# A change to a kernel

A Trainium2 kernel in raw Bass. Each change is traced through the code before it is run; then its result is given, and at the end why.

## The inputs

From the reference program:

~~~python
D_MODEL = 1024
BATCH = 1
SEQ = 512
DEPTH = 2
N_MIXERS = 2
EXPAND = 2
D_INNER = EXPAND * D_MODEL
HEAD_SIZE = 64
N_HEADS = D_INNER // HEAD_SIZE
LORA_DECAY = 64
LORA_A = 64
LORA_V = 32
N_LERP = 6
CONV_WIDTH = 3
N_RWKV = (DEPTH + 1) // 2
N_CONV = DEPTH // 2
RMS_EPS = 1e-6
GN_EPS = 64e-5
L2_EPS = 1e-12
DEPTH_2 = 1
CHUNK = 64
Q_BLOCK = 128
MIX = D_MODEL
W_LRU = MIX // 2
LRU_BLOCKS = 8
LRU_BW = W_LRU // LRU_BLOCKS
LRU_C = 8.0
CONV_A = 4
SB_HEADS = 4
SB_DH = MIX // 4 // SB_HEADS
SB_W = SB_HEADS * SB_DH
DF_HEADS = 4
DF_DV = MIX // 4 // DF_HEADS
DF_DQK = DF_DV // 2
DF_W = DF_HEADS * DF_DV
D_FF = ((8 * D_MODEL // 3 + 255) // 256) * 256
CONV_FF = 3
EPS = 1e-6
IN_SIZES = [W_LRU, W_LRU, SB_W, SB_W, SB_W, DF_W, DF_W, DF_W]
P_IN = sum(IN_SIZES)
_drawn_inputs = setup_inputs
def setup_inputs(seed=0):
    out = dict(first_inputs(seed))
    for name, value in second_inputs(seed + 1).items():
        if name != "x":
            out[name + "_2"] = value
    return out
def setup_inputs(seed=0):
    import zlib
    import numpy as np
    out = dict(_drawn_inputs(seed))
    spreads = {}
    factors = {'a_w1': 3.423,
     'a_w2': 3.43,
     'a_lnw': 3.863,
     'a_lnb': 3.524,
     'norm1_g_2': 3.2,
     'conv_a_b_2': 8.134,
     'b_rgate_2': 34.947,
     'b_igate_2': 32.836,
     'lam_k1_2': 8.0,
     'subln_g_2': 27.882,
     'norm2_g_2': 11.216,
     'conv_ff_b_2': 23.057,
     'final_g_2': 22.881}
    for name, (base, spread) in spreads.items():
        noise = np.random.default_rng([zlib.crc32(name.encode()), seed]).standard_normal(out[name].shape)
        drawn = base * np.exp(spread * noise) if base else spread * noise
        out[name] = __import__('jax').numpy.asarray(drawn.astype(out[name].dtype))
    for name, factor in factors.items():
        out[name] = (out[name] * factor).astype(out[name].dtype)
    return out
~~~

## The kernel

This version passes the check below. Parts that the changes do not touch are left out, as marked.

~~~python
from contextlib import ExitStack
import numpy as np
import concourse.bass as bass
from concourse import mybir
ALU = mybir.AluOpType
ACT = mybir.ActivationFunctionType
AX_X = mybir.AxisListType.X
F32 = mybir.dt.float32
F32R = mybir.dt.float32r
P = 128
T = 512
D = 1024
# ... lines 13 to 15 left out
HD = 64
NCH = T // HD
TB = T // P
# ... lines 19 to 24 left out
FC = DFF // P
# ... lines 26 to 37 left out
          ("subln_g_2", P),
          ("norm2_g_2", D), ("conv_ff_w_2", 6 * DFF), ("conv_ff_b_2", 2 * DFF), ("final_g_2", D)]
PCOL = {}
_at = 0
for _name, _len in PARAMS:
    PCOL[_name] = _at
    _at += _len // P
NPAR = _at
CONSTS = [("ident", P), ("head_sum", P), ("head_mean", P), ("row_mean", P), ("center", P), ("score_mask", 2 * HD),
          ("level_first", HD), ("level_mask", 5 * HD), ("scan_keep", T), ("eye", HD),
          ("minus_after", P), ("minus_all", P), ("before", P)]
CCOL = {}
_at = 0
for _name, _len in CONSTS:
    CCOL[_name] = _at
    _at += _len
NCON = _at
def constants():
    c = np.zeros((P, NCON), np.float32)
    i, j = np.meshgrid(np.arange(P), np.arange(P), indexing="ij")
    same = (i // HD) == (j // HD)
    def put(name, a):
        c[:, CCOL[name]:CCOL[name] + a.shape[1]] = a
    put("ident", i == j)
    put("head_sum", same)
    put("head_mean", same / HD)
    put("row_mean", np.full((P, P), 1.0 / D))
    put("center", 1.0 * (i == j) - same / HD)
# ... lines 66 to 72 stand in the diff
    put("minus_after", -1.0 * (i > j))
    put("minus_all", -np.ones((P, P)))
    put("before", i < j)
    return c
def distances():
    d = np.zeros((P, DIST[-1]), np.float32)
    for b in range(TB):
        t, s = np.meshgrid(b * P + np.arange(P), np.arange((b + 1) * P), indexing="ij")
        d[:, DIST[b]:DIST[b + 1]] = np.where(s // HD <= t // HD, np.abs(t - s), FAR)
    return d
def need(eng, sem, n):
    if isinstance(n, int) and n <= 0:
        return
    eng.wait_ge(sem, n)
def apart(eng):
    eng.nop(nofuse=True)
class Sems:
    def __init__(self, nc, ctx, phase):
        self.nc, self.ctx, self.phase, self.have = nc, ctx, phase, {}
        ctx.callback(self.clear)
    def __call__(self, name):
        if name not in self.have:
            self.have[name] = self.ctx.enter_context(self.nc.semaphore(f"{self.phase}_{name}"))
        return self.have[name]
    def clear(self):
        numbers = sorted(s.num for s in self.have.values())
        first = 0
        for n in range(1, len(numbers) + 1):
# ... lines 101 to 113 left out
def norm_factor(act, S, tag, bank, rstd, eps):
    act.activation(rstd, bank, ACT.Ln, bias=eps).then_inc(S(tag + "_ln"), 1)
    act.wait_ge(S(tag + "_ln"), 1)
    act.activation(rstd, rstd, ACT.Exp, scale=-0.5).then_inc(S(tag + "_rstd"), 1)
def program(nc, ins, out):
    with ExitStack() as top:
        def sbt(ctx, name, shape, dt=F32, side="left"):
            return ctx.enter_context(nc.sbuf_tensor(name, shape, dt, side=side))
        def pair(ctx, name, chunks, side="left"):
            return [sbt(ctx, name + part, [P, chunks, T], F32R, side) for part in ("_hi", "_lo")]
        psum = top.enter_context(nc.psum_tensor("bank", [P, 8, T], F32))
        bank = [psum[:, i, :] for i in range(8)]
# ... lines 126 to 129 left out
        C = {n: con[:, CCOL[n]:CCOL[n] + k] for n, k in CONSTS}
        V = {n: par[:, PCOL[n]:PCOL[n] + k // P] for n, k in PARAMS}
        K = dict(con_at=con_at, nc=nc, ins=ins, out=out, bank=bank, psum=psum, C=C, V=V, eps=eps, con=con, par=par, sbt=sbt, pair=pair)
        with ExitStack() as right:
# ... lines 134 to 143 left out
            with ExitStack() as left:
                K["lerp"] = {n: pair(left, f"lerp_{n}", DC) for n in "kv"}
                K["r_all"] = nc.dram_tensor("r_all", (IC, P, T), F32).ap()
# ... lines 147 to 150 left out
def lerp_phase(K):
    nc, ins, bank, C, V = (K[n] for n in ("nc", "ins", "bank", "C", "V"))
# ... lines 153 to 155 left out
    with ExitStack() as ctx:
        S = Sems(nc, ctx, "lerp")
# ... lines 158 to 224 left out
        def _(act):
# ... lines 226 to 232 left out
            def split(n):
                act.wait_ge(S(f"w{n % RING}"), 16 * (n // RING) + 16)
                need(act, S("g_mm"), n - RING + 1)
                act.activation(w_hi[:, n % RING, :], raw[:, n % RING, :], ACT.Copy).then_inc(S("whi"), 1)
            def hi(e):
# ... lines 238 to 241 left out
                act.activation(pairs[name][0][:, j, :], full[:, e % 2, :], ACT.Copy).then_inc(S("lerp_hi"), 1)
            def kept(n, j):
# ... lines 244 to 249 left out
                act.activation(to, h[:, j, :], ACT.Copy, scale=rest[:, n, j:j + 1]).then_inc(S("own" if n == 0 else "own_w"), 1)
# ... lines 251 to 264 left out
            for n in range(N):
# ... lines 266 to 274 left out
                if n == 6:
                    act.wait_ge(S("hid_mm"), 2)
                    act.activation(hidden[LORA:P, :], bank[1][LORA:P, :], ACT.Copy).then_inc(S("hid"), 1)
                if n < IC:
                    need(act, S("gate"), n - 1)
                    act.activation(thg[:, n % 2, :], bank[2 + n % JOBS][:, :], ACT.Tanh, scale=0.5).then_inc(S("thg"), 1)
# ... lines 281 to 283 left out
                else:
# ... lines 285 to 289 left out
                    act.activation(thg[:, c % 2, :], bank[2 + n % JOBS][:, :], ACT.Copy).then_inc(S("r_out"), 1)
# ... lines 291 to 294 left out
        def _(pe):
            pe.wait_ge(S("row_mean"), 16)
            pe.wait_ge(S("norm_sum"), DC - 1)
            pe.matmul(bank[0][:, :], C["row_mean"], total, start=True, stop=True).then_inc(S("norm_mean"), 1)
# ... lines 299 to 426 left out
def rwkv_phase(K):
    nc, ins, bank, psum, C, V = (K[n] for n in ("nc", "ins", "bank", "psum", "C", "V"))
# ... lines 429 to 431 left out
    with ExitStack() as ctx:
        S = Sems(nc, ctx, "mix")
# ... lines 434 to 453 left out
        LA = sbt(ctx, "LA", [P, 2, TB, 2, HD])
        MK = sbt(ctx, "MK", [P, 2, TB, 2, HD])
        XK = sbt(ctx, "XK", [P, TB, 2, P])
        NTG = sbt(ctx, "NTG", [P, TB, 2, P])
        tok = {n: sbt(ctx, f"{n}_tok", [P, TB, P]) for n in ("kd", "be", "v")}
        inv, low, invT = (sbt(ctx, n, [P, 2, TB, HD]) for n in ("inv", "low", "invT"))
        swapT = sbt(ctx, "swapT", [P, TB, HD])
        rh, rh_at = placed("rh")
        phi = sbt(ctx, "phi", [P, NCH, HD])
        st = sbt(ctx, "st", [P, NCH, HD])
        yc = sbt(ctx, "yc", [P, T])
        yv, yv_at = placed("yv")
        halves = {"nsq": (nn, over_("nn_hi", cum_at, T), over_("nn_lo", nn_at, T)),
                  "ysq": (yv, over_("yv_hi", rh_at, T), over_("yv_lo", yv_at, T)),
                  "bon": (kraw, over_("bon_hi", vT_at, T), over_("bon_lo", kraw_at, T))}
        sums_at = K["con_at"] + 4 * CCOL["head_sum"]
        head_sum, head_mean = (over_("exact_" + n, sums_at + 4 * P * k, P) for k, n in enumerate(("sum", "mean")))
        K["head_mean"] = head_mean
        chan = lambda n, i: mixpar[:, n, i:i + 1]
        block = ctx.enter_context(nc.Block())
        GK, GV = bank[0:2]
        half = T // 2
        YS = [bank[2 + j][:, 0:half] for j in range(2)]
        STATE = [bank[3 - j][:, half:T] for j in range(2)]
        ROT = bank[4:6]
        X = bank[6:8]
        chunks = lambda ap: ap.rearrange("p (n t) -> p n t", t=HD)
        over = lambda ap, n: ap.rearrange("p (o k) -> p o k", o=1).broadcast_to([ap.shape[0], n, ap.shape[1]])
        pairs = lambda ap: ap.rearrange("p (b t) -> p b t", t=2 * HD)
# ... lines 483 to 488 stand in the diff
        def run(step):
            def loop(eng):
                for c in range(IC):
                    step(c)
            return loop
        def cols(n):
            return slice(n * HD, (n + 1) * HD)
        def more(c):
            return not (isinstance(c, int) and c >= IC - 2)
        @block.sync
        def _(sp):
            def load(c, p=None):
                need(sp, S("wlo_k"), c)
                sp.dma_start(raw["k"][:, :], ins["w_k"][c]).then_inc(S("w_k"), 16)
                need(sp, S("lora_mm"), 2 * c)
                sp.dma_start(lora[:, :], ins["lora2"][c]).then_inc(S("w_lora"), 16)
                need(sp, S("wlo_v"), 2 * c)
                sp.dma_start(raw["v"][:, :], ins["w_v"][c]).then_inc(S("w_v"), 16)
                need(sp, S("rt"), c)
                need(sp, S("bon"), c)
                sp.dma_start(rraw[:, :], K["r_all"][c]).then_inc(S("r_in"), 16)
            load(0)
            load(1)
            with sp.Fori(2, IC) as c:
                load(c)
            sp.wait_ge(S("k_mm"), IC)
            for g in range(LOADED):
# ... lines 516 to 518 left out
        def _(pool):
            def halved(sem, n):
                whole, hi, lo = halves[sem]
                pool.wait_ge(S(sem), n + 1)
                apart(pool)
                pool.tensor_scalar(hi[:, :], whole[:, :], 1.0, 0.0, ALU.mult, ALU.add).then_inc(S(sem + "_hi"), 1)
                pool.wait_ge(S(sem + "_hi"), n + 1)
                apart(pool)
# ... lines 527 to 541 left out
            def prepare(n, p):
                pool.wait_ge(S("tanh_w"), n + 1)
                apart(pool)
# ... lines 545 to 549 left out
                apart(pool)
                pool.tensor_scalar(kp[:, :], tha[:, :], chan(n, 2), chan(n, 3), ALU.mult, ALU.add)\
                    .then_inc(S("kfac"), 1)
            def rate(n):
                pool.wait_ge(S("kfac"), n + 1)
                apart(pool)
                pool.tensor_scalar(tha[:, :], tha[:, :], 0.5, 0.5, ALU.mult, ALU.add).then_inc(S("a"), 1)
            def chunk_ends(n, p):
                pool.wait_ge(S("exp"), 2 * n + 1)
                need(pool, S("st"), 7 * (n - 1))
                apart(pool)
                pool.tensor_scalar(ends[:, p, :].rearrange("p (n t) -> p n t", t=1), decays[:, :, HD:HD + 1], 1.0, 0.0,
                                   ALU.mult, ALU.add).then_inc(S("ends"), 1)
            def key_weights(n):
                pool.wait_ge(S("w_k"), 16 * n + 16)
                pool.wait_ge(S("k_mm"), n)
                pool.tensor_scalar(wts["k"][0][:, :], raw["k"][:, :], 1.0, 0.0, ALU.mult, ALU.add)\
                    .then_inc(S("whi_k"), 1)
            def finished(c, p):
                pool.wait_ge(S("yrs"), c + 1)
                apart(pool)
                pool.tensor_tensor(yc[:, :], yc[:, :], yv[:, :], ALU.mult).then_inc(S("yn"), 1)
                pool.wait_ge(S("yn"), c + 1)
                apart(pool)
                pool.tensor_scalar(yc[:, :], yc[:, :], chan(c, 6), chan(c, 7), ALU.mult, ALU.add).then_inc(S("affine"), 1)
                pool.wait_ge(S("affine"), c + 1)
                pool.wait_ge(S("bonus"), c + 1)
                apart(pool)
                pool.tensor_tensor(yc[:, :], yc[:, :], bonus[:, p, :], ALU.add).then_inc(S("plus"), 1)
# ... lines 579 to 587 stand in the diff
                if last:
                    pool.wait_ge(S("inv0"), 2 * IC)
                    out_halves(range(10))
                if c > 0:
                    halved("ysq", c - 1)
                if not last:
                    rate(c + 1)
                if more(c):
                    key_weights(c + 2)
                if not last:
                    read_halves(c + 1)
                    chunk_ends(c + 1, 1 - q)
                    if c > 0:
                        finished(c - 1, 1 - q)
            pool.memset(decays[:, :, 0:1], 1.0).then_inc(S("ones"), 1)
            key_halves(0)
            prepare(0, 0)
            rate(0)
            read_halves(0)
            chunk_ends(0, 0)
            run(step)(pool)
            out_halves(range(10, IC - 1))
            halved("ysq", IC - 1)
        @block.scalar
        def _(act):
            def tanh_decay(n, q):
                act.wait_ge(S("lora_mm"), 2 * n + 1)
                need(act, S("cum"), n)
                act.activation(ld[:, :], GV[:, :], ACT.Tanh, bias=chan(n, 0), scale=0.5).then_inc(S("tanh_w"), 1)
            def tanh_rate(n, q):
                act.wait_ge(S("lora_mm"), 2 * n + 2)
                need(act, S("bet"), n)
                act.activation(tha[:, :], GK[:, :], ACT.Tanh, bias=chan(n, 1), scale=0.5)\
                    .then_inc(S("tanh_a"), 1)
            def exps(n):
# ... lines 623 to 628 left out
                act.activation(cum[:, :], cum[:, :], ACT.Exp, scale=-1.0).then_inc(S("exp"), 1)
            def keys(n, q):
                act.wait_ge(S("k_mm"), n + 1)
                need(act, S("kap"), n)
                act.activation(kk[:, :], GK[:, :], ACT.Copy, scale=chan(n, 4)).then_inc(S("kk0"), 1)
                need(act, S("kp"), n)
                need(act, S("bsum_mm"), n)
                act.activation(kraw[:, :], GK[:, :], ACT.Copy).then_inc(S("kraw"), 1)
# ... lines 637 to 639 left out
            def values(n):
                act.wait_ge(S("v_mm"), n + 1)
                need(act, S("bonus"), n)
                need(act, S("turn_mm"), 4 * (n - 1) + 2)
                act.activation(vT[:, :], GV[:, :], ACT.Copy).then_inc(S("vT"), 1)
            def split(n, name):
                act.wait_ge(S("w_" + name), 16 * n + 16)
                need(act, S(name + "_mm"), n)
                act.activation(wts[name][0][:, :], raw[name][:, :], ACT.Copy).then_inc(S("whi_" + name), 1)
            def key_log(n):
                act.wait_ge(S("nclamp"), n + 1)
                act.activation(nn[:, :], nn[:, :], ACT.Ln, scale=float(2 ** 20)).then_inc(S("nln"), 1)
            def key_root(n):
                act.wait_ge(S("nln"), n + 1)
                act.activation(nn[:, :], nn[:, :], ACT.Exp, scale=-0.5, bias=eps[:, 2:3]).then_inc(S("nrs"), 1)
            def output_log(c):
                act.wait_ge(S("var_mm"), c + 1)
                act.activation(yv[:, :], ROT[0][:, :], ACT.Ln, bias=eps[:, 1:2]).then_inc(S("yln"), 1)
            def output_root(c):
                act.wait_ge(S("yln"), c + 1)
                act.activation(yv[:, :], yv[:, :], ACT.Exp, scale=-0.5).then_inc(S("yrs"), 1)
            def turned(c, k):
                act.wait_ge(S("turn_mm"), 4 * c + k + 1)
                if k == 0:
                    src = ROT[0][:, :].rearrange("p (b h k) -> p b h k", h=2, k=HD)
                    for j in range(2):
                        act.activation(XK[rows[1 - j], :, 1, 0:HD], src[rows[j], :, 1, :], ACT.Copy, scale=-1.0)
                    act.activation(XK[:, :, 0, 0:HD], src[:, :, 0, :], ACT.Copy, scale=-1.0).then_inc(S("turned"), 1)
                else:
# ... lines 669 to 674 stand in the diff
                elif lv < LV:
                    act.wait_ge(S("up"), (LV - 1) * c + lv)
                else:
                    act.wait_ge(S("inv"), inv_count(c, LV))
                for j in range(2):
                    act.activation(swapT[rows[1 - j], :, :], invT[rows[j], 1, :, :], ACT.Copy).then_inc(S("swap"), 1)
            def outputs(c):
                act.wait_ge(S("y_mm"), c + 1)
                need(act, S("gated"), c)
                y_banks = psum[:, 2:4, 0:half].rearrange("p j (b t) -> p b j t", t=HD)
                act.activation(parity(yc[:, :]), y_banks, ACT.Copy).then_inc(S("y"), 1)
                act.activation(parity(yv[:, :]), y_banks, ACT.Square).then_inc(S("ysq"), 1)
            def out_split(g):
                act.wait_ge(D(f"w{g % RAW}"), 16 * (g // RAW) + 16)
                need(act, D("used"), g - RING + 1)
                act.activation(out_hi[:, g % RING, :], out_raw[:, g % RAW, :], ACT.Copy).then_inc(D("whi"), 1)
            def y_whole(*ks):
                for k in ks:
                    act.wait_ge(S("gated"), k + 1)
                    act.activation(y[0][:, k, :], gate[:, k, :], ACT.Copy).then_inc(D("y1_hi"), 1)
            def step(c, p=None):
                last = isinstance(c, int) and c == IC - 1
                first = isinstance(c, int) and c == 0
# ... lines 698 to 703 stand in the diff
                turned(c, 0)
                swapped(c, 1)
                swapped(c, 2)
                turned(c, 1)
                if not last:
                    keys(c + 1, 1 - q)
                else:
                    out_split(2)
                swapped(c, 3)
                turned(c, 2)
                if not last:
                    tanh_decay(c + 1, 1 - q)
                    tanh_rate(c + 1, 1 - q)
                turned(c, 3)
                if last:
                    out_split(3)
                if not first:
                    outputs(c - 1)
                swapped(c, 4)
                act.wait_ge(S("mv_mm"), c + 1)
                for h, from_ in enumerate((ROT[1], GV)):
                    act.activation(XK[:, :, h, HD:P], thin(from_[:, 0:half]), ACT.Copy).then_inc(S("mv"), 1)
                act.preload_act_table_set("natural_log")
                if not last:
                    key_log(c + 1)
                swapped(c, LV)
                if not first:
# ... lines 731 to 734 left out
                for h in range(2):
                    act.activation(NTG[:, :, h, :], X[h][:, :].rearrange("p (b t) -> p b t", t=P), ACT.Copy)\
# ... lines 737 to 755 left out
            for n, exact in (("head_sum", head_sum), ("head_mean", head_mean)):
                act.activation(exact[:, :], C[n], ACT.Copy).then_inc(S("exact"), 1)
            split(0, "k")
            split(0, "v")
            keys(0, 0)
# ... lines 761 to 774 left out
        def _(pe):
# ... lines 776 to 811 left out
                over_heads("ysq", c, ROT[0], head_mean).then_inc(S("var_mm"), 1)
            def key_sums(n):
                pe.wait_ge(S("tanh_a"), n + 1)
                over_heads("nsq", n, GK, head_sum).then_inc(S("nn_mm"), 1)
            def bonus_sums(n):
                pe.wait_ge(S("nclamp"), n + 1)
                over_heads("bon", n, GK, head_sum).then_inc(S("bsum_mm"), 1)
            def scores(lhs, out, q):
                for b in range(TB):
                    for k, src in enumerate((kap[:, :], rt[:, q, :])):
                        for h in range(2):
                            for j in range(2):
                                tk = cols(2 * b + j)
                                m = pe.matmul(out[h][rows[j], cols(2 * b + k)], lhs[rows[h], tk], src[rows[h], tk],
                                              start=True, stop=True)
                return m
            def turn(c, k):
                if k < 2:
                    pe.wait_ge(S("mk"), 2 * c + k + 1)
                else:
                    pe.wait_ge(S("turned"), 4 * c + k - 1)
                src = (kap, vT, bet, kd)[k]
                for b in range(TB):
                    tk = slice(b * P, (b + 1) * P)
                    if k == 1:
                        m = pe.matmul(ROT[k % 2][:, tk], src[:, tk], C["center"], start=True, stop=True)
                    else:
                        m = pe.transpose(ROT[k % 2][:, tk], src[:, tk], C["ident"])
# ... lines 840 to 845 stand in the diff
                        for j in range(2):
                            m = pe.matmul(X[h][rows[j ^ h], cols(b)], LA[rows[j], h, b, 0, :], inv[rows[j], h, b, :],
                                          start=True, stop=True)
                m.then_inc(S("low_mm"), 1)
            def up_products(c, lv):
                pe.wait_ge(S("low"), LV * c + lv + 1)
                pe.wait_ge(S("swap"), 2 * ((LV + 1) * c + lv + 1))
                apart(pe)
                for b in range(TB):
                    for h in range(2):
                        for j in range(2):
                            right = invT[rows[j], 0, b, :] if h == 0 else swapT[rows[1 - j], b, :]
                            m = pe.matmul(X[h][rows[j], cols(TB + b)], low[rows[j ^ h], h, b, :], right,
                                          start=True, stop=True)
                m.then_inc(S("up_mm"), 1)
            def mixed_values(c):
                if c < IC - 1:
                    pe.wait_ge(S("tanh_w"), c + 2)
                else:
                    pe.wait_ge(S("vT"), c + 1)
                pe.wait_ge(S("turned"), 4 * c + 4)
                apart(pe)
                for b in range(TB):
                    for h in range(2):
                        for j in range(2):
                            m = pe.matmul((ROT[1], GV)[h][rows[j ^ h], cols(b)], MK[rows[j], h, b, 0, :],
                                          tok["v"][rows[j], b, rows[h]], start=True, stop=True)
                m.then_inc(S("mv_mm"), 1)
            def chain(c, i):
                b, j = divmod(i, 2)
                pe.wait_ge(S("st"), 7 * c + i)
                apart(pe)
# ... lines 878 to 882 left out
                if i == 1:
                    pe.wait_ge(S("rh"), c + 1)
                    apart(pe)
# ... lines 886 to 916 left out
                        yield from projected(0, k, whole=False)
                for k in range(IC - 2):
                    yield from projected(1, k)
                for k in (IC - 2, IC - 1):
                    for n in range(2):
                        yield from projected(n, k)
            project = projection()
            def step(c, p=None):
                q = c % 2 if p is None else p
                last = isinstance(c, int) and c == IC - 1
                first = isinstance(c, int) and c == 0
                keys = iter(()) if last else dense(c + 1, "k", GK)
                values = iter(()) if last else dense(c + 1, "v", GV)
                def fill(some, k, late=0):
                    for _ in range(late if last else k):
                        next(project if last else some, None)
                def states(i):
                    if not first:
                        chain(c - 1, i)
                pe.wait_ge(S("bet"), c + 1)
                pe.wait_ge(S("kap"), c + 1)
                pe.wait_ge(S("rt"), c + 1)
                need(pe, S("tkg"), 2 * c)
                apart(pe)
                scores(bet, X, q).then_inc(S("la_mm"), 1)
                pe.wait_ge(S("kd"), c + 1)
                need(pe, S("phi"), 2 * c)
# ... lines 944 to 964 stand in the diff
                up_products(c, 2)
                states(6)
                turn(c, 2)
                if not last:
                    low_rank(c + 1)
                else:
                    fill(keys, 0, 3)
                low_products(c, 3)
                states(7)
                turn(c, 3)
                fill(keys, 0, 3)
                up_products(c, 3)
                if not last:
                    key_sums(c + 1)
                else:
                    fill(keys, 0, 3)
                mixed_values(c)
                low_products(c, 4)
                need(pe, S("ysq"), c)
                apart(pe)
                for i in range(NCH):
                    b, j = divmod(i, 2)
                    for h in range(2):
                        pe.matmul(YS[j][rows[h], cols(b)], tok["v"][rows[j], b, rows[h]], MK[rows[j], h, b, 1, :],
                                  start=(b == 0), stop=False, skip_group_check=True)
                fill(values, 2)
                up_products(c, 4)
                fill(keys, 0, 3)
                if not first:
                    variances(c - 1)
                fill(values, 6, 3)
                pe.wait_ge(S("mv"), 2 * c + 2)
                pe.wait_ge(S("inv"), inv_count(c, LV))
                pe.wait_ge(S("swap"), 2 * (LV + 1) * (c + 1))
                apart(pe)
                for b in range(TB):
                    for h in range(2):
                        for j in range(2):
                            left = invT[rows[j], 0, b, :] if h == 0 else swapT[rows[1 - j], b, :]
                            m = pe.matmul(X[h][rows[j], b * P:(b + 1) * P], left, XK[rows[j ^ h], b, h, :],
                                          start=True, stop=True)
# ... lines 1006 to 1011 stand in the diff
                for i in range(1, NCH - 1):
                    b, j = divmod(i, 2)
                    for h in range(2):
                        pe.matmul(ROT[j][rows[h], cols(TB + b)], NTG[rows[j], b, h, 0:HD],
                                  tok["be"][rows[j], b, rows[h]], start=True, stop=True)
                for i in range(NCH):
                    b, j = divmod(i, 2)
                    for h in range(2):
                        m = pe.matmul(ROT[j][rows[h], cols(b)], NTG[rows[j], b, h, 0:HD], LA[rows[j], h, b, 1, :],
                                      start=True, stop=True)
                m.then_inc(S("phi_mm"), 1)
                for i in range(NCH):
                    b, j = divmod(i, 2)
                    for h in range(2):
                        m = pe.matmul(YS[j][rows[h], cols(b)], NTG[rows[j], b, h, HD:P], LA[rows[j], h, b, 1, :],
                                      start=False, stop=False, skip_group_check=True)
                m.then_inc(S("y_own"), 1)
                if not last:
                    bonus_sums(c + 1)
                fill(values, 24, 3)
                pe.wait_ge(S("y_own"), c + 1)
                apart(pe)
                for i in range(NCH - 1):
                    b, j = divmod(i, 2)
                    for h in range(2):
                        pe.matmul(STATE[j][rows[h], cols(b)], tok["kd"][rows[j], b, rows[h]],
                                  tok["v"][rows[j], b, rows[h]], start=False, stop=False, skip_group_check=True)
# ... lines 1039 to 1057 left out
        def _(dve):
            def decay(n):
                dve.wait_ge(S("ld"), n + 1)
                need(dve, S("bet"), n)
                dve.tensor_tensor_scan(cum[:, :], C["scan_keep"], ld[:, :], 0.0, ALU.mult, ALU.add)\
# ... lines 1063 to 1123 left out
            def masked(dst, src, sem):
                dve.tensor_tensor(dst.rearrange("p b k t -> p b (k t)"), pairs(src), over(C["score_mask"], TB),
                                  ALU.mult).then_inc(S(sem), 1)
# ... lines 1127 to 1131 left out
            both = lambda t: t.rearrange("p h b k -> p (h b) k")
            def out_split(g, parts=(0, 1)):
                dve.wait_ge(D("whi"), g + 1)
                if g == 2:
                    dve.wait_ge(S("v_mm"), IC)
                at = slice(parts[0] * DC * P // 2, (parts[-1] + 1) * DC * P // 2)
                low = split_lo(dve, out_lo[:, g % RING, at], out_raw[:, g % RAW, at], out_hi[:, g % RING, at])
                if 1 in parts:
                    low.then_inc(D("wlo"), 1)
            def step(c, p=None):
                q = c % 2 if p is None else p
                last = isinstance(c, int) and c == IC - 1
                first = isinstance(c, int) and c == 0
                def states(i):
                    if not first:
                        state(c - 1, 1 - q, i)
                def masked_low(lv):
                    dve.wait_ge(S("low_mm"), LV * c + lv + 1)
                    dve.tensor_tensor(low[:, :, :, :], heads(0), over2(C["level_mask"][:, lv * HD:(lv + 1) * HD]),
                                      ALU.mult).then_inc(S("low"), 1)
                def added(lv):
                    dve.wait_ge(S("up_mm"), LV * c + lv + 1)
                    up = dve.tensor_tensor(invT[:, :, :, :], invT[:, :, :, :], heads(half), ALU.add)
                    if lv < LV - 1:
                        up.then_inc(S("up"), 1)
                        dve.wait_ge(S("up"), (LV - 1) * c + lv + 1)
                        dve.transpose(both(inv[:, :, :, :]), both(invT[:, :, :, :])).then_inc(S("inv"), 1)
# ... lines 1159 to 1169 stand in the diff
                dve.wait_ge(S("inv0"), 2 * c + 2)
                dve.transpose(both(inv[:, :, :, :]), both(invT[:, :, :, :])).then_inc(S("inv"), 1)
                dve.wait_ge(S("mk_mm"), c + 1)
                masked(MK[:, 0], ROT[0][:, :], "mk")
                masked_low(0)
                states(2)
                masked(MK[:, 1], ROT[1][:, :], "mk")
                if last:
                    out_split(1, (0,))
                added(0)
                states(3)
                masked_low(1)
                states(4)
                if not last:
                    split(c + 1, "v", 0, 2)
                else:
                    out_split(1, (1,))
                added(1)
                states(5)
                masked_low(2)
                states(6)
                if not last:
                    split(c + 1, "v", 1, 2)
                else:
                    out_split(2, (0,))
                added(2)
                states(7)
# ... lines 1197 to 1219 left out
                for j in range(2):
                    at = slice(2, 7, 2) if j == 0 else slice(1, 6, 2)
                    dve.tensor_tensor(phi[:, at, :], thin(ROT[j][:, half:T])[:, 1 - j:4 - j, :], over(C["eye"], 3),
                                      ALU.add).then_inc(S("phi"), 1)
                dve.tensor_tensor(parity(rh[:, :]), psum[:, 4:6, 0:half].rearrange("p j (b t) -> p b j t", t=HD),
# ... lines 1225 to 1258 left out
def inv_count(c, lv):
    return LVL * c + lv + 1
def dense_phase(K):
    nc, ins, out, bank, psum, C, V, sbt, gate, eps = (K[n] for n in ("nc", "ins", "out", "bank", "psum", "C", "V",
# ... lines 1263 to 1266 left out
    SB_SCALE, DF_SCALE = 64 ** -0.5, 32 ** -0.5
# ... lines 1268 to 1309 left out
    with ExitStack() as ctx:
        S = K["dense"]
# ... lines 1312 to 1315 left out
        def over(name, at, chunk, chunks, dt=F32R):
            return nc.alloc_sbuf_tensor_at(name, [P, chunks, T], dt, offset=at + 4 * T * chunk)
# ... lines 1318 to 1334 left out
        h = [over("h_hi", zone_at, 0, DC), over("h_lo", zone_at, DC, DC)]
# ... lines 1336 to 1341 left out
        zs = psum[:, 2:5, :].rearrange("p b t -> p (b t)")[:, 0:ZN]
# ... lines 1343 to 1351 left out
        m_hi = [over("m_hi_a", room_at, 28, 4), over("m_hi_b", gate_at, DC + TB, 4)]
        m_lo = over("m_lo", gate_at, 0, DC)
        m = lambda k: (m_hi[k // 4][:, k % 4, :], m_lo[:, ORDER[k], :])
        z, uu, uth, ufull = room[:, 28:30, :], room[:, 30:32, :], room[:, 32, :], room[:, 33, :]
        parts = [(over(f"ff_{n}", a, 0, IC), over(f"ff_{n}_end", room_at, c, FC - IC))
# ... lines 1357 to 1401 left out
        def _(pe):
# ... lines 1403 to 1425 left out
            def totals(tag):
                for name, at in SUMS[tag]:
                    pe.wait_ge(S(f"{tag}_sum_{name}"), DC - 1)
                    pe.matmul(bank[at][:, :], C["row_mean"], sq[name][:, 0, :], start=True, stop=True)\
# ... lines 1430 to 1440 left out
            def token_factors():
                pe.wait_ge(S("rr"), 1)
                for b in range(TB):
                    t = pe.matmul(bank[6][:, b:b + 1], rs[:, 1, b * P:(b + 1) * P], C["ident"][:, 0:1], start=True,
# ... lines 1445 to 1500 left out
            def attention():
                steps = between()
                def fill(n, s_):
                    for _ in range(STEPS[n][s_]):
                        next(steps)
# ... lines 1506 to 1514 left out
                for n in range(4):
                    hp, op = rows[n % 2], rows[1 - n % 2]
                    fill(n, 0)
                    if n == 2:
                        pe.wait_ge(S("copied"), evacuated(ITEMS.index(("q", 15))))
                    for b in range(TB):
# ... lines 1521 to 1529 left out
                        fill(n, 1 + b)
                    pe.wait_ge(S("spm"), 2 * n + 2)
                    for i in range(TB - 1, -1, -1):
                        at = ZAT[i]
                        t = pe.matmul(zs[:, at:at + N(i)], C["minus_after"], sp_[:, at:at + N(i)], start=True,
                                      stop=(i == TB - 1), skip_group_check=True)
                        for j in range(i + 1, TB):
                            t = pe.matmul(zs[:, at + (j - i) * P:at + N(i)], C["minus_all"],
# ... lines 1538 to 1540 left out
                    fill(n, 5)
                    pe.wait_ge(S("dscore"), 4 * n + 4)
                    for b in range(TB):
# ... lines 1544 to 1546 left out
                        for j in range(b + 1):
                            t = pe.transpose(bank[b % 2][:, j * P:(j + 1) * P],
                                             pr[:, 0, DIST[b] + j * P:DIST[b] + (j + 1) * P], C["ident"])
                        t.then_inc(S("pT_mm"), 1)
                    fill(n, 6)
# ... lines 1552 to 1561 left out
                    fill(n, 7)
# ... lines 1563 to 1570 left out
                    fill(n, 8)
# ... lines 1572 to 1574 left out
                    fill(n, 9)
# ... lines 1576 to 1593 left out
        def _(act):
            def split(g):
# ... lines 1596 to 1600 left out
                act.activation(w_hi[:, g % RING, 0:width], raw[:, g % RAW, 0:width], ACT.Copy).then_inc(S("whi"), 1)
            def out_stage(tag, step, extra_work=None):
                for n in range(DC):
# ... lines 1604 to 1607 left out
                    if gain:
                        act.activation(h[0][:, n, :], x[:, n, :], ACT.Copy, scale=gains(gain, n))\
                            .then_inc(S(f"h{step}_hi"), 1)
                    for name, _ in SUMS[tag]:
                        if n > 1:
                            act.wait_ge(S(f"{tag}_sum_{name}"), n - 1)
                        scale = V["final_norm"][:, n:n + 1] if name == "next" else 1.0
                        act.activation(sq[name][:, min(n, 1), :], x[:, n, :], ACT.Square, scale=scale)\
# ... lines 1616 to 1623 left out
            def conv_stage():
                for n in range(IC):
                    g = AT["conv"] + 4 * n + RING
                    split(g)
                    if n == 0:
                        factor("out1", "plain", 0)
                        act.activation(rs[:, 1, :], rs[:, 0, :], ACT.Exp, scale=-1.0).then_inc(S("out1_rvar"), 1)
                        act.wait_ge(S("out1_rvar"), 1)
                        act.activation(rs[:, 0, :], rs[:, 0, :], ACT.Exp, scale=-0.5).then_inc(S("out1_rstd"), 1)
# ... lines 1633 to 1635 left out
                    act.activation(cv, cu, ACT.Copy, scale=V["b_conv"][:, 2 * IC + n:2 * IC + n + 1])\
# ... lines 1637 to 1642 left out
                    act.activation(th, sg, ACT.Tanh, scale=0.5).then_inc(S("th"), 1)
                    split(g + 3)
                keep(IC - 1)
            def keep(n):
                act.wait_ge(S("full"), n + 1)
                act.activation(y[0][:, n, :], full, ACT.Copy).then_inc(S("y2_hi"), 1)
            def small_parameters():
                act.activation(lp[:, 0, :], V["lru_lambda_2"], ACT.Abs).then_inc(S("sp_abs"), 1)
                act.wait_ge(S("sp_abs"), 1)
                act.activation(lp[:, 1, :], lp[:, 0, :], ACT.Exp, scale=-1.0).then_inc(S("sp_e"), 1)
# ... lines 1653 to 1656 left out
            def lru(n, part):
                if part == 0:
                    act.wait_ge(S("copied"), evacuated(ITEMS.index(("y", n))))
                    need(act, S("ix"), n)
                    act.activation(xc, xy[:, n % 2, :], ACT.Identity, bias=V["conv_a_b_2"][:, n:n + 1],
                                   scale=V["conv_a_w_2"][:, 12 + n:13 + n]).then_inc(S("xc0"), 1)
                    need(act, S("lru_out"), n)
                    act.activation(gl, xy[:, 2 + n % 2, :], ACT.Square).then_inc(S("ysq"), 1)
                elif part == 1:
                    t = turn_of(ITEMS.index(("g", n)))
                    for g, dst in enumerate((rr, ii)):
                        act.wait_ge(S("rg_mm"), 2 * n + g + 1)
                        act.activation(dst, bank[BANK[(t + g) % 2]][:, :], ACT.Tanh, bias=lp[:, 8 + g, n:n + 1],
                                       scale=0.5).then_inc(S("gate"), 1)
                    act.wait_ge(S("yin"), n + 1)
                    act.activation(gl, gl, ACT.Tanh, scale=GELU).then_inc(S("yth"), 1)
                    act.wait_ge(S("la"), n + 1)
# ... lines 1674 to 1677 left out
                    act.activation(g2, g1, ACT.Ln, bias=one[:, 0:1], scale=-1.0).then_inc(S("ln2"), 1)
                    act.activation(g1, g1, ACT.Ln, bias=tiny[:, 0:1], scale=-2.0).then_inc(S("ln1"), 1)
                elif part == 3:
                    act.wait_ge(S("lndiff"), n + 1)
                    act.activation(g1, g1, ACT.Exp, scale=0.5).then_inc(S("gam"), 1)
            def in_stage():
                for k in range(4):
                    split(AT["in2"] + k + RING)
                    if k == 0:
                        factor("out2", "plain", 0)
                        act.activation(rs[:, 1, :], rs[:, 0, :], ACT.Exp, scale=-1.0).then_inc(S("out2_rvar"), 1)
                        act.wait_ge(S("out2_rvar"), 1)
                        act.activation(rs[:, 0, :], rs[:, 0, :], ACT.Exp, scale=-0.5).then_inc(S("out2_rstd"), 1)
# ... lines 1691 to 1693 left out
                        act.activation(rs[:, 1, :], rs[:, 1, :], ACT.Exp, scale=-0.5).then_inc(S("out2_rstd2"), 1)
            def whole(k):
                if k == 0:
                    act.wait_ge(S("lru_out"), LRUCH)
                act.activation(m(k)[0], mixed[:, ORDER[k], :], ACT.Copy).then_inc(S("m_hi"), 1)
# ... lines 1699 to 1719 left out
            def attention():
# ... lines 1721 to 1727 left out
                for n in range(4):
                    hp, op = rows[n % 2], rows[1 - n % 2]
                    act.wait_ge(S("zabs"), n + 1)
                    act.activation(za, za, ACT.Exp, scale=-1.0).then_inc(S("sb_e"), 1)
# ... lines 1732 to 1734 left out
                    for b in range(TB):
                        act.wait_ge(S("dmax"), 4 * n + b + 1)
                        for m_ in range(2):
                            act.activation(pr[:, m_, DIST[b]:DIST[b + 1]], pr[:, m_, DIST[b]:DIST[b + 1]], ACT.Exp,
                                           bias=ds_[:, 0, m_, b:b + 1], scale=DF_SCALE,
# ... lines 1740 to 1744 left out
                    for b in range(TB):
                        act.wait_ge(S("pT_mm"), 4 * n + b + 1)
                        need(act, S("do_mm"), n)
                        act.activation(pT[:, DIST[b]:DIST[b + 1]], bank[b % 2][:, 0:(b + 1) * P], ACT.Copy)\
# ... lines 1749 to 1753 left out
                    act.activation(mixed[hp, 4 + n // 2, :], bank[6][hp, :], ACT.Copy).then_inc(S("sb_out"), 1)
# ... lines 1755 to 1757 left out
                    act.activation(do[hp, :], bank[6][op, :], ACT.Copy).then_inc(S("do"), 1)
                    behind(n, 8)
                    if n % 2:
# ... lines 1761 to 1765 left out
                        act.activation(dsq, dsq, ACT.Exp, scale=-0.5).then_inc(S("drs"), 1)
# ... lines 1767 to 1771 left out
            def up_stage():
                for n in range(FC):
                    g = AT["up"] + 2 * n + RING
                    for q in range(2):
                        split(g + q)
                        if n == q == 0:
                            factor("out3", "plain", 0)
                            act.activation(rs[:, 0, :], rs[:, 0, :], ACT.Exp, scale=-0.5).then_inc(S("out3_rstd"), 1)
# ... lines 1780 to 1782 left out
                        act.activation(uu[:, q, :], z[:, q, :], ACT.Identity, bias=V["conv_ff_b_2"][:, at:at + 1],
                                       scale=V["conv_ff_w_2"][:, 4 * FC + at:4 * FC + at + 1]).then_inc(S("u0"), 1)
                        if q == 0:
                            act.wait_ge(S("tap1"), 2 * n + 1)
                            act.activation(uth, uu[:, 0, :], ACT.Tanh, scale=0.5).then_inc(S("uth"), 1)
                    act.wait_ge(S("ff"), n + 1)
                    act.activation(ff[0](n), ufull, ACT.Copy).then_inc(S("ff_hi"), 1)
# ... lines 1790 to 1798 left out
            act.activation(rs[:, 0, :], rs[:, 0, :], ACT.Exp, scale=-0.5).then_inc(S("down_rstd"), 1)
        @block.vector
        def _(dve):
# ... lines 1802 to 1922 left out
            def lru(n, part):
# ... lines 1924 to 1933 left out
                elif part == 1:
                    dve.wait_ge(S("gate"), 2 * n + 1)
                    dve.tensor_scalar(rr, rr, m4[:, n:n + 1], m4[:, n:n + 1], ALU.mult, ALU.add)\
                        .then_inc(S("la"), 1)
# ... lines 1938 to 1962 left out
            def channels(k, from_):
                scale = SB_SCALE if k in (8, 9) else 1.0
                dve.scalar_tensor_tensor(out=proj[:, k - 8, :], in0=from_[:, :], scalar=scale, in1=rs[:, 1, :],
# ... lines 1966 to 2028 left out
            def attention():
                for n in range(4):
                    behind(n, 0)
                    for b in range(TB):
# ... lines 2033 to 2038 left out
                        dve.scalar_tensor_tensor(out=some, in0=far, scalar=-SLOPE[n] / DF_SCALE,
                                                 in1=psum[:, 0:2, 0:(b + 1) * P], op0=ALU.mult, op1=ALU.add)\
# ... lines 2041 to 2084 left out
            def diagonal(t, done):
                mask = C["before"].rearrange("p (o t) -> p o t", o=1).broadcast_to([P, 2, P])
# ... lines 2087 to 2164 left out
def kernel(**inputs):
# ... lines 2166 to 2169 left out
    ins = {n: nc.dram_tensor(f"in_{n}", a.shape, F32, kind="ExternalInput").ap() for n, a in arrays.items()}
# ... lines 2171 to 2175 left out
~~~

## The check

Each version is built for the chip and then run in the instruction-level simulator with its race detector on. The run must end, and the outputs must be finite and agree with the reference within bounds. A version can fail by a data race, a semaphore race, a deadlock, NaN or inf, wrong values, a read of memory that it has not written, or a refusal by the build. The simulator fills memory that was never written with NaN and refuses most reads of bytes that still belong to an earlier tile.

## Change 1, to the kernel above

~~~diff
--- before.py
+++ after.py
@@ -66,7 +66,7 @@
     twice = lambda a: np.tile(a[0:HD, 0:HD], (2, 1))
     put("score_mask", np.concatenate([-1.0 * twice(j > i), 1.0 * twice(j >= i)], 1))
     below = lambda n: (i // (2 * n) == j // (2 * n)) & (i % (2 * n) >= n) & (j % (2 * n) < n)
-    put("level_first", twice(below(1).T))
+    put("level_first", -1.0 * twice(below(1).T))
     put("level_mask", np.concatenate([twice(below(1 << k)) for k in range(1, LVL)], 1))
     put("scan_keep", np.tile((np.arange(T) % HD != 0), (P, 1)))
     put("eye", twice(i == j))
@@ -483,6 +483,7 @@
         thin = lambda ap: ap.rearrange("p (b t) -> p b t", t=HD)
         parity = lambda ap: ap.rearrange("p (b j t) -> p b j t", j=2, t=HD)
         rows = (slice(0, HD), slice(HD, P))
+        scored = lambda k: psum[:, 6:8, :].rearrange("p h (b k t) -> p h b k t", k=2, t=HD)[:, :, :, k, :]
         heads = lambda at: psum[:, 6:8, at:at + half].rearrange("p h (b t) -> p h b t", t=HD)
         over2 = lambda ap: ap.rearrange("p (o q k) -> p o q k", o=1, q=1).broadcast_to([P, 2, TB, HD])
         LV = 5
@@ -579,9 +580,16 @@
                 pool.wait_ge(S("plus"), c + 1)
                 apart(pool)
                 pool.tensor_tensor(gate[:, c, :], gate[:, c, :], yc[:, :], ALU.mult).then_inc(S("gated"), 1)
+            def reads_masked(c):
+                pool.wait_ge(S("la"), 2 * c + 2)
+                pool.wait_ge(S("inv0"), 2 * c + 2)
+                apart(pool)
+                pool.tensor_tensor(LA[:, :, :, 1, :], LA[:, :, :, 1, :], over2(C["score_mask"][:, HD:2 * HD]), ALU.mult)\
+                    .then_inc(S("la_reads"), 1)
             def step(c, p=None):
                 q = c % 2 if p is None else p
                 last = c == IC - 1
+                reads_masked(c)
                 if not last:
                     key_halves(c + 1)
                     prepare(c + 1, 1 - q)
@@ -669,6 +677,10 @@
                     act.activation(tok[("v", "be", "kd")[k - 1]][:, :, :],
                                    ROT[k % 2][:, :].rearrange("p (b t) -> p b t", t=P), ACT.Copy)\
                         .then_inc(S("turned"), 1)
+            def chunk_matrix(c):
+                act.wait_ge(S("inv0"), 2 * c + 1)
+                for k in range(2):
+                    act.activation(LA[:, :, :, k, :], scored(k), ACT.Copy, scale=2.0 * k - 1.0).then_inc(S("la"), 1)
             def swapped(c, lv):
                 if lv == 0:
                     act.wait_ge(S("inv0"), 2 * c + 2)
@@ -698,6 +710,7 @@
                 q = c % 2 if p is None else p
                 if last:
                     y_whole(5, 6, 7)
+                chunk_matrix(c)
                 swapped(c, 0)
                 if last:
                     y_whole(8, 9, 10, 11, 12, 13)
@@ -840,6 +853,8 @@
                 m.then_inc(S("turn_mm"), 1)
             def low_products(c, lv):
                 pe.wait_ge(S("inv"), inv_count(c, lv))
+                if lv == 0:
+                    pe.wait_ge(S("la"), 2 * c + 2)
                 apart(pe)
                 for b in range(TB):
                     for h in range(2):
@@ -944,21 +959,21 @@
                 need(pe, S("rh"), c)
                 apart(pe)
                 scores(kd, ROT, q).then_inc(S("mk_mm"), 1)
-                fill(keys, 11, 10)
+                fill(keys, 6, 10)
                 low_products(c, 0)
                 states(1)
-                fill(keys, 3, 3)
+                fill(keys, 4, 3)
                 up_products(c, 0)
                 states(2)
                 turn(c, 0)
-                fill(keys, 3, 3)
+                fill(keys, 4, 3)
                 low_products(c, 1)
                 states(3)
-                fill(keys, 3, 3)
+                fill(keys, 4, 3)
                 up_products(c, 1)
                 states(4)
                 turn(c, 1)
-                fill(keys, 1, 3)
+                fill(keys, 2, 3)
                 low_products(c, 2)
                 states(5)
                 fill(keys, 3, 3)
@@ -1006,6 +1021,7 @@
                 m.then_inc(S("tkg_mm"), 1)
                 fill(values, 8, 9)
                 pe.wait_ge(S("tkg"), 2 * c + 2)
+                pe.wait_ge(S("la_reads"), c + 1)
                 if not first:
                     pe.wait_ge(S("yln"), c)
                 apart(pe)
@@ -1159,11 +1175,7 @@
                     else:
                         up.then_inc(S("inv"), 1)
                 dve.wait_ge(S("la_mm"), c + 1)
-                for h in range(2):
-                    masked(LA[:, h], X[h][:, :], "la")
-                dve.wait_ge(S("la"), 2 * c + 2)
-                dve.tensor_tensor(both(invT[:, :, :, :]), LA[:, :, :, 0, :].rearrange("p h b k -> p (h b) k"),
-                                  over(C["level_first"], 2 * TB), ALU.mult).then_inc(S("inv0"), 1)
+                dve.tensor_tensor(invT[:, :, :, :], scored(0), over2(C["level_first"]), ALU.mult).then_inc(S("inv0"), 1)
                 dve.wait_ge(S("inv0"), 2 * c + 1)
                 dve.tensor_tensor(both(invT[:, :, :, :]), both(invT[:, :, :, :]), over(C["eye"], 2 * TB), ALU.add)\
                     .then_inc(S("inv0"), 1)
~~~

### Trace

1. The diff, in order.
- `level_first`: sign becomes -1.
- `scored(k)`: view of PSUM banks 6 and 7, [P, h, b, t], taking columns `2*b + k` of 64.
- Pool `reads_masked(c)`: multiplies LA's k=1 half in place by `score_mask[:, HD:2*HD]`, increments `la_reads`; it opens each Pool step.
- ACT `chunk_matrix(c)`: copies banks 6 and 7 to LA, scale -1 and +1, increments `la` twice; placed before `swapped(c, 0)`.
- PE `low_products`: at lv 0 it also waits `la` >= 2c+2.
- PE `fill(keys, ...)` counts: 11,3,3,3,1 become 6,4,4,4,2; the following 3 stays.
- PE waits `la_reads` >= c+1 after `tkg`.
- DVE: two `masked(LA...)` calls and the `la` wait go; `inv0` is made straight from PSUM.

2. Sign of `inv0`. Before: LA k=0 = -X*(j>i), times `below(1).T`, whose ones sit at i even, j = i+1, all inside j>i. Now X times -`below(1).T`. The values are the same. No other printed line reads `level_first`.

3. Is an unmasked LA k=0 right in `low_products`? The lhsT is LA, so row i of the product is the sum over k of L[i,k]*inv[k,j]. At lv 0 inv has 2x2 diagonal blocks, and the level mask keeps i in the later block of a pair and j in the earlier. Every k that contributes lies in j's block, hence k < i. Those entries were never masked, and the same holds with blocks of 4 to 32. The extra entries reach only outputs that are multiplied by 0. They were finite before, since the old code multiplied the same X by 0.

4. LA k=1. ACT writes +X and Pool multiplies by (j>=i), as the old mask did. The PE readers are the `LA[rows[j], h, b, 1, :]` loops for `phi_mm` and `y_own`, both after `pe.wait_ge(S("la_reads"), c + 1)`. Value and order are right.

5. Operand legality. `scored(0)` is [128,2,4,64] with steps 512,128,1, three free dims. The passing `rh` tensor_tensor already uses an unmergeable three-dim PSUM pattern. DVE has one PSUM input and one SBUF input, all starting at partition 0. Pool touches only LA and con, both SBUF, fp32. ACT reads two banks as `outputs` does. Nothing illegal appears.

6. Bank conflict in 6 and 7. PE scores increment `la_mm`; DVE waits c+1, reads, and increments `inv0` to 2c+1; ACT waits 2c+1 and then reads. Thus DVE's read is over before ACT's begins. DVE's next instructions work on invT and on ROT bank 4, and `masked_low(0)`, which reads banks 6 and 7 again, waits for `low_mm`. PE writes X next in `low_products(c, 0)`, behind `la` >= 2c+2. At c=0 that is 2, at c=7 it is 16, at c=15 it is 32; ACT alone increments, two per step. No conflict remains.

7. LA overwritten too early? ACT at c+1 sits behind `inv0` 2c+3, behind `la_mm` c+2, which follows the PE's LA readers of step c; the Trainium skill states that matmuls start and complete in program order. Pool's write of step c is upstream of those readers through `la_reads`. Pool's write and PE's lv 0 to 4 reads touch different 256-byte runs. The chain holds.

8. Removed DVE wait on `la`: it guarded only the read of LA by DVE, which is gone. The new first write of invT stands behind `la_mm`, and PE had waited `swap` 2*(LV+1)*(c+1) in the previous step, so ACT's reads of invT are over.

9. Does Pool's new first wait close a cycle? `reads_masked(c)` needs ACT's `chunk_matrix(c)` and DVE's `inv0`. Pool's next work, `key_halves(c + 1)`, depends on ACT `keys(c + 1)`, which stands later in the same ACT step than `chunk_matrix(c)`. On that path nothing before `chunk_matrix(c)` needs Pool's step c. ACT's tail (lines 737 to 755) is left out, so its waits cannot be checked.

10. The fill counts. `fill(some, k)` calls `next` k times, and `keys` is a new generator each step, `dense(c + 1, "k", GK)`. Calls on it when not last, before: 11+3+3+3+1+3 = 24. All other `fill(keys, 0, 3)` lines give 0 when not last. After: 6+4+4+4+2+3 = 23. One call is lost.

11. How many does dense need? Its body is left out. The operands printed are a weight chunk in hi and lo parts (`wts[name]`) and a `lerp` pair with DC chunks; D/P = 8. Three products hi*hi, hi*lo, lo*hi over 8 chunks are 24 matmuls, exactly the old total. `values` gets 2+6+8 and then an ample 24 that drains it; `keys` has no such drain in the printed lines. With one matmul per `next`, whether the yield stands after each or between them, the 24th call issues the last matmul and its `k_mm` increment. Could the tail at 1039 to 1057 drain it? That would be too late, as step 12 shows.

12. Run c=0. Of dense(1, "k"), 23 matmuls are issued and `k_mm` stays at 1 from the prologue. ACT passes `turned(0, 1)` and enters `keys(1, 1)`, which does `act.wait_ge(S("k_mm"), n + 1)`, that is `k_mm` >= 2. It stops there, so `turned(0, 2)`, `tanh_decay(1)` and `tanh_rate(1)` never run. PE goes on at most to `turn(0, 3)`: `pe.wait_ge(S("turned"), 4 * c + k - 1)` asks for 2, which `turned(0, 1)` gives. It cannot pass `key_sums(1)`, whose wait is `tanh_a` >= 2, and `tanh_a` comes from ACT's `tanh_rate(1)`, which stands behind the blocked `keys`. So no tail drain in the PE step is reached. Pool also waits on `nsq` or `tanh_w`. The engines wait for ever.

13. The last step draws on `project` with unchanged late counts, so it plays no part; the hang would come at c=0.

14. Weighing. The mask algebra, bank order and LA reuse close. The only fault found is the lost `next`, certain on every schedule if dense needs 24 calls, which the old exact sum and the 3x8 count both indicate. Should dense finish in 23 calls, nothing else printed fails. The forecast is a hang in the first head-pair step, with ACT waiting for `k_mm` >= 2.

Verdict before the run: it deadlocks (chance of passing: 20 in 100).

### Result

The version deadlocked.

~~~text
DeadlockException: Deadlock detected!
simulate(): machine quiescent with 8 timeline(s) still parked — deadlock:
  The program has branches, so an instruction said to be still to come may never run.
  Core 0: ACT is stuck at I-2769 (EventSemaphore, just before kernel.py:641): mix_k_mm (Sem146) is 1 and must be >= 2. Everything found on this core that adds to it has run; PE I-4047 (Matmult, kernel.py:805) is the last in program order.
  Core 0: SP is stuck at I-23605 (FusedRegOps, just before kernel.py:505): mix_lora_mm (Sem139) is 2 and must be >= 4. PE I-4317 (Matmult, kernel.py:815) would add 1, but comes 1 instruction after I-4316, where PE is stuck; 29 more instructions would add to it.
  Core 0: PL is stuck at I-1845 (EventSemaphore, just before kernel.py:525): mix_nsq (Sem153) is 1 and must be >= 2. ACT I-2776 (Activation, kernel.py:647) would add 1, but comes 5 instructions after I-2769, where ACT is stuck; 14 more instructions would add to it.
  Core 0: DVE is stuck at I-12778 (TensorTensor, kernel.py:1166): mix_low_mm (Sem215) is 3 and must be >= 4. PE I-4336 (Matmult, kernel.py:862) would add 1, but comes 19 instructions after I-4316, where PE is stuck; 76 more instructions would add to it.
  Core 0: PE is stuck at I-4316 (EventSemaphore, just before kernel.py:815): mix_kk0 (Sem186) is 1 and must be >= 2. ACT I-2770 (Activation, kernel.py:641) would add 1, but comes 1 instruction after I-2769, where ACT is stuck; 14 more instructions would add to it.
~~~

## Trying a fix

Steps 10 to 12 already found it: the counts on `keys` fell from 24 to 23. ACT at 641 waits for `mix_k_mm` 2 and finds 1, so `mix_kk0` stays at 1 and stops PE at 815. The repair must supply the lost call; `fill(keys, 2, 3)` also regains the old running total of 21.

~~~diff
--- before.py
+++ after.py
@@ -974,5 +974,5 @@
                 states(4)
                 turn(c, 1)
-                fill(keys, 2, 3)
+                fill(keys, 3, 3)
                 low_products(c, 2)
                 states(5)
~~~

The calls become 6+4+4+4+3+3 = 24, the old total, all before `turn(c, 2)`, so `k_mm` should reach c+2 and free ACT's `keys`. The late count stays 3, so the last step is unchanged. The hang hid the rest of the change: the Pool's masking of LA and its `la_reads` wait have not been tried beyond the first step, yet their printed orderings close. Chance of passing: 88 in 100.

The patched version passed the check.

The run confirms that 24 calls suffice and that the masking on Pool and the `la_reads` wait pass in every step; the patched version was not run on a chip. The patch cures the fault and gives up one number of the redistribution. Raising another `keys` count instead, such as the later `fill(keys, 3, 3)`, would also make 24 calls before `turn(c, 2)`. The forecast's "have not been tried beyond the first step" is too generous: PE had not reached `la_reads` even there.

## Why change 1 failed

The rule comes from the code: an increment carried by a generator's last piece exists only if enough `next` calls reach it, and no wait makes up for a missing call. Before the change the calls on `keys` came to exactly what `dense` needs, with no draining call behind them. A chip would hang too, because the instruction stream holds no increment to satisfy the wait.

The trace in hindsight. The forecast was right, and steps 10 to 12 decided it. Step 12 gives only a loose upper bound for PE: "PE goes on at most to `turn(0, 3)`". PE stopped before `low_products(0, 3)`, where `mix_kk0` is 1 and must be 2; `low_rank(c + 1)` stands there in the printed step, and the wait is likely in its left-out body. Step 11 inferred 24 pieces from 3 x 8 without the body of `dense`; the two runs show that 23 calls are too few and 24 enough. The patched version keeps the mask, bank and LA changes, so no other fault surfaced there.

To carry over. When a change redistributes `fill` counts over a generator that emits instructions, add up the calls per step before and after for each generator, and check that the piece carrying its semaphore increment is still reached.
